# A change to a kernel

A Trainium2 kernel in Tile. Each change is traced through the code before it is run; then its result is given, and at the end why.

## The inputs

From the reference program:

~~~python
D_MODEL = 1024
BATCH = 1
SEQ = 256
DEPTH = 1
HEAD_DIM = 64
DSA_HEADS = 16
DSA_KV_DIM = 64
IDX_HEADS = 8
IDX_DIM = 32
DSA_TOPK = 256
NSA_HEADS = 16
NSA_KV_HEADS = 2
NSA_GROUP = NSA_HEADS // NSA_KV_HEADS
CMP_BLOCK = 32
CMP_STRIDE = 16
SEL_BLOCK = 64
SEL_TOPN = 4
WINDOW = 512
SSD_INNER = 2 * D_MODEL
SSD_HEAD_DIM = 64
SSD_HEADS = SSD_INNER // SSD_HEAD_DIM
SSD_GROUPS = 4
SSD_HPG = SSD_HEADS // SSD_GROUPS
SSD_STATE = 128
SSD_CONV_DIM = SSD_INNER + 2 * SSD_GROUPS * SSD_STATE
CONV_WIDTH = 4
SSD_CHUNK = 128
D_FF = 4 * D_MODEL
Q_BLOCK = 128
EPS = 1e-6
NEG = -1e30
IN_SPLITS = (DSA_HEADS * HEAD_DIM, DSA_KV_DIM, DSA_KV_DIM, IDX_HEADS * IDX_DIM, IDX_DIM, IDX_HEADS,
             NSA_HEADS * HEAD_DIM, 6 * NSA_KV_HEADS * HEAD_DIM, 3 * NSA_HEADS,
             SSD_INNER, SSD_CONV_DIM, SSD_HEADS, 3 * D_MODEL)
D_IN = sum(IN_SPLITS)
DEPTH_2 = 2
EPS_RMS = 1e-6
EPS_LN = 1e-5
W_CONV = D_MODEL
CONV_K = 31
W_POOL = D_MODEL
POOL_WINDOWS = (2, 4, 8, 16)
def setup_inputs(seed=0):
    out = dict(first_inputs(seed))
    for name, value in second_inputs(seed + 1).items():
        if name != "x":
            out[name + "_2"] = value
    return out
def setup_inputs(seed=0):
    import zlib
    import numpy as np
    out = dict(_drawn_inputs(seed))
    spreads = {}
    factors = {'dsa_q_norm': 8.0,
     'dsa_k_norm': 8.0,
     'nsa_q_norm': 8.0,
     'nsa_k_norm': 8.0,
     'nsa_cmp_pos': 8.0,
     'ssd_conv_b': 3.809,
     'ssd_d': 6.833,
     'ssd_norm_g': 5.202,
     'norm2_g': 3.207,
     'norm_even_2': 7.798,
     'conv_a_b_2': 61.642,
     'ln_a_g_2': 64.0,
     'ln_a_b_2': 64.0,
     'pool_b_2': 31.372,
     'pool_scale_2': 2.826,
     'norm_odd_2': 39.04,
     'conv_c_b_2': 36.08,
     'b_rg_2': 195.674,
     'b_ig_2': 64.0,
     'final_norm_2': 23.088}
    for name, (base, spread) in spreads.items():
        noise = np.random.default_rng([zlib.crc32(name.encode()), seed]).standard_normal(out[name].shape)
        drawn = base * np.exp(spread * noise) if base else spread * noise
        out[name] = jnp.asarray(drawn.astype(out[name].dtype))
    for name, factor in factors.items():
        out[name] = (out[name] * factor).astype(out[name].dtype)
    return out
~~~

## The kernel

This version passes the check below. Parts that the changes do not touch are left out, as marked.

~~~python
from collections import deque
from contextlib import ExitStack
import numpy as np
import concourse.bass as bass
import concourse.tile as tile
from concourse import mybir
import concourse._compat as _compat
def _quiet(msg, *args, **kwargs):
    pass
_compat.warn_once_per_call_stack = _quiet
try:
    bass._b.log.warn_once_per_call_stack = _quiet
except Exception:
    pass
_compat.log.warn_once_per_call_stack = _quiet
F32 = mybir.dt.float32
F32R = mybir.dt.float32r
BF = mybir.dt.bfloat16
I32 = mybir.dt.int32
AF = mybir.ActivationFunctionType
OP = mybir.AluOpType
AX = mybir.AxisListType
P = 128
T = 256
D = 1024
BIG = -1e30
EPS = 1e-6
EPS_LN = 1e-5
_O = {}
# ... lines 30 to 34 left out
def _r(name, a, b):
    return np.arange(_O[name] + a, _O[name] + b)
XTOK = [("dv", 64), ("iw", 8), ("vs", 128), ("vw", 128), ("ng", 48), ("sdt", 32)]
XO = {}
# ... lines 39 to 42 left out
NX = _off
SLOT_HEADS = [j + 8 * s for j in range(8) for s in range(2)]
# ... lines 45 to 57 left out
CH = 1024
def pack_weights(i):
    out = []
    def w_chunk(m, cols):
        out.append(m[:, cols].reshape(8, P, P).transpose(1, 0, 2).reshape(P, CH))
    def x_chunks(m, cols, nk=8):
        n = len(cols)
        for k in range(0, nk, 2):
            b = np.zeros((P, 2, 512), np.float32)
            b[:, :, :n] = m[k * P:(k + 2) * P][:, cols].reshape(2, P, n).transpose(1, 0, 2)
            out.append(b.reshape(P, CH))
    def o_chunks(m):
        for k in range(m.shape[0] // P):
            out.append(m[k * P:(k + 1) * P])
# ... lines 72 to 106 left out
            w_chunk(we, base * D + np.arange(t * P, t * P + P))
    wo = i["w_out_even_2"][0]
    o_chunks(wo[D:])
    o_chunks(wo[:D])
    wi = i["w_in_odd_2"][0]
    for t in range(24):
        w_chunk(wi, np.arange(t * P, t * P + P))
    o_chunks(i["w_out_odd_2"][0])
    return np.stack(out)
FF_LAG = 3
VEC = {}
def _vec_layout():
    o = 0
    for n, w in (("scw", 96), ("scb", 24), ("sng", 16), ("dk", 1), ("dq", 1), ("nq", 1), ("nk", 3), ("pos", 32),
                 ("caw", 248), ("cab", 8), ("lng", 8), ("lnb", 8), ("pb", 8), ("psc", 8),
                 ("ccw", 48), ("ccb", 12), ("brg", 12), ("big", 12), ("lam", 12)):
        VEC[n] = (o, o + w)
        o += w
    return o
NVEC = _vec_layout()
def pack_vec(i):
    v = np.zeros((P, NVEC), np.float32)
    def put(n, a):
        v[:, VEC[n][0]:VEC[n][1]] = a
    order = list(range(16, 24)) + list(range(16))
    tiles = lambda a: a.reshape(-1, P).T
    cw = i["ssd_conv_w"][0].reshape(4, 24, P)[:, order]
    put("scw", cw.transpose(2, 1, 0).reshape(P, 96))
    put("scb", i["ssd_conv_b"][0].reshape(24, P)[order].T)
    put("sng", tiles(i["ssd_norm_g"][0]))
    for n, a in (("dk", i["dsa_k_norm"][0]), ("dq", i["dsa_q_norm"][0]), ("nq", i["nsa_q_norm"][0])):
        put(n, np.concatenate([a, a])[:, None])
    put("nk", np.concatenate([i["nsa_k_norm"][0]] * 2, axis=1).T)
    put("pos", i["nsa_cmp_pos"][0].reshape(2, 16, 2, 64).transpose(2, 3, 0, 1).reshape(P, 32))
    put("caw", i["conv_a_w_2"][0].reshape(31, 8, P).transpose(2, 1, 0).reshape(P, 248))
    for n, a in (("cab", "conv_a_b_2"), ("lng", "ln_a_g_2"), ("lnb", "ln_a_b_2"), ("pb", "pool_b_2"),
                 ("psc", "pool_scale_2"), ("ccb", "conv_c_b_2"), ("brg", "b_rg_2"), ("big", "b_ig_2"),
                 ("lam", "lru_lambda_2")):
        put(n, tiles(i[a][0]))
    put("ccw", i["conv_c_w_2"][0].reshape(4, 12, P).transpose(2, 1, 0).reshape(P, 48))
    return v
ROWS = ["norm1_g", "norm2_g", "norm_even_2", "norm_odd_2", "final_norm_2"]
def pack_rows(i):
    g = np.stack([i[n].reshape(D) for n in ROWS])
    s = np.stack([i[n].reshape(32) for n in ("ssd_dt_bias", "ssd_a_log", "ssd_d")]).reshape(1, 96)
    return g, s
def pack_small(i):
    cw = i["nsa_cmp_w"][0].reshape(2, 16, P, 64).transpose(0, 2, 1, 3)
    cw = np.concatenate([np.concatenate([cw[0], cw[0]], axis=2).reshape(P, 2048), cw[1].reshape(P, 1024)], axis=1)
    pw = i["pool_w_2"][0].reshape(4, 2, P, 256).transpose(2, 0, 1, 3).reshape(P, 2048)
    rg = i["w_rg_2"][0].transpose(1, 0, 2).reshape(P, 1536)
    ig = i["w_ig_2"][0].transpose(1, 0, 2).reshape(P, 1536)
    return cw, pw, rg, ig
CON = {}
def _con_layout():
    o = 0
    for n, w in (("id", 128), ("tri", 128), ("cm", 128), ("sm", 128), ("bo", 128), ("bo2", 2),
                 ("va", 32), ("vm", 32), ("rc", 64)):
        CON[n] = (o, o + w)
        o += w
    return o
NCON = _con_layout()
def consts():
    c = np.zeros((P, NCON), np.float32)
    def put(n, a):
        c[:, CON[n][0]:CON[n][1]] = a
    r = np.arange(P)
    put("id", np.eye(P))
    put("tri", r[:, None] <= r[None, :])
    put("cm", np.where(r[None, :] > r[:, None], BIG, 0.0))
    put("sm", np.where(r[:, None] > r[None, :], BIG, 0.0))
    put("bo", (r[:, None] // 64) == (r[None, :] // 64))
    put("bo2", ((r[:, None] // 64) == np.arange(2)[None, :]) / 64.0)
    t = np.arange(2)[None, :, None] * P + r[:, None, None]
    n = np.arange(16)[None, None, :]
    vis = (16 * n + 31 <= t) & (n < 15)
    put("va", np.where(vis, 0.0, BIG).reshape(P, 32))
    put("vm", vis.reshape(P, 32))
    rc = np.stack([1.0 / np.minimum(np.arange(1, 17), w) for w in (2, 4, 8, 16)])
    put("rc", np.broadcast_to(rc.reshape(1, 64), (P, 64)))
    return c
def body(tc, x, wst, vec, gains, rows, con, cmpw, poolw, rgw, igw, out, dbg=None):
    nc = tc.nc
    PE, V, A, G, SY = nc.tensor, nc.vector, nc.scalar, nc.gpsimd, nc.sync
    nch = wst.shape[0]
    with ExitStack() as ctx:
        pool = lambda name, bufs, **k: ctx.enter_context(tc.tile_pool(name=name, bufs=bufs, **k))
        cst = pool("cst", 1)
        wp = pool("wp", 4)
        act = pool("act", 1)
        sm = pool("sm", 2)
        psum = pool("ps", 1, space=bass.MemoryType.PSUM)
        ctx.enter_context(tc.manual_schedule())
        def dump(name, ap):
            if dbg and name in dbg:
                d = dbg[name]
                if ap.dtype == F32R:
                    ap = ap.bitcast(F32)
                SY.dma_start(d, ap)
        WB, RB, LOOK = 4, 4, 2
        raw, spl = {}, {}
        shapes = {}
        st = {"load": 0, "split": 0, "get": 0, "lo": 0}
        def shape_of(c):
            return shapes.get(c, (1, CH))
        def load_to(c):
            while st["load"] <= min(c, nch - 1):
                i = st["load"]
                t = wp.tile([P, CH], F32, name="raw", tag="raw", bufs=RB)
                SY.dma_start(t, wst[i])
                raw[i] = t
                st["load"] += 1
        lo_pool = {"n": 0, "of": 1}
        def split_to(c):
            while st["split"] <= min(c, nch - 1):
                i = st["split"]
                load_to(i)
                h = wp.tile([P, CH], F32R, name="whi", tag="whi", bufs=WB)
                l = wp.tile([P, CH], F32R, name="wlo", tag="wlo", bufs=WB)
                w = raw.pop(i)
                A.activation(h, w, AF.Copy)
                st["lo"] += lo_pool["n"]
                if st["lo"] >= lo_pool["of"]:
                    st["lo"] -= lo_pool["of"]
                    G.tensor_tensor(l, w, h.bitcast(F32), op=OP.subtract)
                else:
                    V.tensor_tensor(l, w, h.bitcast(F32), op=OP.subtract)
                spl[i] = (h, l)
                st["split"] += 1
                load_to(i + RB)
        def chunk(nk):
            c = st["get"]
            split_to(c + LOOK)
            st["get"] += 1
            h, l = spl.pop(c)
            v = lambda t: t.rearrange("p (k n) -> p k n", k=nk)
            return v(h), v(l)
        side = deque()
        later = deque()
        def tick(n=1):
            for _ in range(len(later)):
                later.popleft()()
            for _ in range(n):
                while side:
                    try:
                        next(side[0])
                        break
                    except StopIteration:
                        side.popleft()
        def drain(upto=None):
            while later:
                later.popleft()()
            while side and (upto is None or upto in side):
                try:
                    next(side[0])
                except StopIteration:
                    side.popleft()
        rate = {"n": 1}
        con_t = cst.tile([P, NCON], F32, name="con_t")
        vec_t = cst.tile([P, NVEC], F32, name="vec_t")
        row_t = cst.tile([P, 96], F32, name="row_t")
        x_sb = cst.tile([P, 2, D], F32, name="x_sb")
        for m in range(2):
            SY.dma_start(x_sb[:, m], x[m * P:(m + 1) * P])
        A.dma_start(con_t, con)
        def gain(i):
            g = act.tile([P, D], F32, name="gain", tag="gain")
            A.dma_start(g, gains[i:i + 1].to_broadcast([P, D]))
            return g
        g_next = gain(0)
        load_to(2)
        A.dma_start(vec_t, vec)
        A.dma_start(row_t, rows.to_broadcast([P, 96]))
        C = lambda n: con_t[:, CON[n][0]:CON[n][1]]
        ident = C("id")
        tri = C("tri")
        def vv(n, i=0, h=slice(0, P)):
            return vec_t[h, VEC[n][0] + i:VEC[n][0] + i + 1]
        idb = cst.tile([P, P], BF, name="idb")
        cmb = cst.tile([P, P], BF, name="cmb")
        smb = cst.tile([P, P], BF, name="smb")
        ones = cst.tile([P, P], F32, name="ones")
        V.tensor_copy(idb, ident)
        V.tensor_copy(cmb, C("cm"))
        V.tensor_copy(smb, C("sm"))
        G.memset(ones, 1.0)
        def f8(i):
            return act.tile([P, 2048], F32, name=f"f{i}", tag=f"f{i}")
        def f9(i):
            return act.tile([P, 2304], F32, name=f"f{i}", tag=f"f{i}")
        def yt():
            return act.tile([P, 8, T], F32R, name="yT", tag="yT", bufs=4)
        def t2(dt=F32):
            return act.tile([P, 512], dt, name="t2", tag="t2", bufs=6)
        def g4():
            return act.tile([P, D], F32, name="g4", tag="g4", bufs=2)
        nsm = {}
        def s(w, tag, dt=F32, bufs=1):
            return sm.tile([P, w], dt, name=tag, tag=tag, bufs=bufs)
        mm_ps = lambda n=512: psum.tile([P, n], F32, name="mm", tag="mm", bufs=4)
        sc_ps = lambda: psum.tile([P, 512], F32, name="sc", tag="sc", bufs=2)
        tp_ps = lambda: psum.tile([P, 512], F32, name="tp", tag="tp", bufs=1)
        o_ps = lambda: psum.tile([P, 512], F32, name="o", tag="o", bufs=1)
        def rsqrt(xa, w, tag):
            y = s(w, tag + "y")
            a = s(40, "nwa")[:, 0:w]
            h = s(40, "nwh", I32)[:, 0:w]
            V.tensor_scalar(h, xa.bitcast(I32), 1, None, op0=OP.logical_shift_right)
            V.tensor_scalar(y.bitcast(I32), h, -1, 1597463007, op0=OP.mult, op1=OP.add)
            for _ in range(3):
                V.scalar_tensor_tensor(a, y, -0.5, y, op0=OP.mult, op1=OP.mult)
                V.tensor_tensor(a, a, xa, op=OP.mult)
                V.scalar_tensor_tensor(y, a, 1.5, y, op0=OP.add, op1=OP.mult)
            return y
        def split_act(src, hi, lo, scale=None, eng=None):
            if scale is None:
                A.activation(hi, src, AF.Copy)
                (eng or V).tensor_tensor(lo, src, hi.bitcast(F32), op=OP.subtract)
            else:
                A.activation(hi, src, AF.Copy, scale=scale)
                V.scalar_tensor_tensor(lo, src, scale, hi.bitcast(F32), op0=OP.mult, op1=OP.subtract)
        def mm3(ps, ah, al, bh, bl, first, last):
            PE.matmul(ps, lhsT=ah, rhs=bh, start=first, stop=False)
            PE.matmul(ps, lhsT=ah, rhs=bl, start=False, stop=False)
            PE.matmul(ps, lhsT=al, rhs=bh, start=False, stop=last)
        def w_tile(ps, xh, xl, ntick=1):
            wh, wl = chunk(8)
            for k in range(8):
                mm3(ps, wh[:, k], wl[:, k], xh[:, k], xl[:, k], k == 0, k == 7)
                if k == 3:
                    tick(rate["n"])
        def x_group(ah, al, nk, n):
            ps = [mm_ps() for _ in range(2)]
            for c in range(nk // 2):
                wh, wl = chunk(2)
                for kk in range(2):
                    k = 2 * c + kk
                    for m in range(2):
                        r = slice(m * P, m * P + P)
                        mm3(ps[m][:, :n], ah(k)[:, r], al(k)[:, r], wh[:, kk, :n], wl[:, kk, :n],
                            k == 0, k == nk - 1)
# ... lines 348 to 350 left out
        def o_chunk(ps, ah, al, first, last):
            wh, wl = chunk(2)
            for m in range(2):
                r = slice(m * P, m * P + P)
                for h in range(2):
                    mm3(ps[2 * m + h], ah[:, r], al[:, r], wh[:, h], wl[:, h], first, last)
        def rms_stats(m, w=D):
            junk = g4()
            ssq = s(1, "ssq")
            A.activation(junk, x_sb[:, m], AF.Square, accum_out=ssq)
            V.tensor_scalar(ssq, ssq, 1.0 / w, EPS, op0=OP.mult, op1=OP.add)
            return rsqrt(ssq, 1, "rn")
        def norm_T(gt, nxt):
            hh = act.tile([P, 8, T], F32R, name="hh", tag="hh")
            hl = act.tile([P, 8, T], F32R, name="hl", tag="hl")
            for m in range(2):
                rs = rms_stats(m)
                for h in range(2):
# ... lines 369 to 375 left out
                    d = (slice(None), slice(4 * h, 4 * h + 4), slice(m * P, m * P + P))
                    split_act(pv, hh[d], hl[d])
            g = gain(nxt)
            return hh, hl, g
        def to_T(src, hi, lo, k0, m, ps=None, eng=None):
            ps = ps if ps is not None else tp_ps()
            for k in range(4):
                PE.transpose(ps[:, k * P:k * P + P], src[:, k * P:k * P + P], ident)
            pv = ps.rearrange("p (k t) -> p k t", k=4)
            d = (slice(None), slice(k0, k0 + 4), slice(m * P, m * P + P))
            split_act(pv, hi[d], lo[d])
        hh, hl, g_next = norm_T(g_next, 1)
        hk = lambda k: hh[:, k]
# ... lines 389 to 393 left out
        ksw = act.tile([P, 512], F32, name="ksw", tag="btok").rearrange("p (i t) -> p i t", i=2)
# ... lines 395 to 399 left out
        def q_evac(ps, dst, key, j):
            A.activation(dst, ps, AF.Copy)
            sq = act.tile([P, T], F32, name="sq", tag="sq", bufs=2)
            A.activation(sq, ps, AF.Square)
            def stats():
                tp = tp_ps()
                for m in range(2):
                    PE.matmul(tp[:, 2 * m:2 * m + 2], lhsT=sq[:, m * P:m * P + P], rhs=C("bo2"),
                              start=True, stop=True)
                V.tensor_scalar(ssq_q[key][:, :, 2 * j:2 * j + 2], tp[:, 0:4].rearrange("p (m s) -> p m s", m=2),
                                EPS, None, op0=OP.add)
            later.append(stats)
        def stat_tile(key, w):
            t = s(2 * w, "ssq_" + key, bufs=1)
            ssq_q[key] = t.rearrange("p (m w) -> p m w", m=2)
            return t
        ssn = stat_tile("n", 20)
        ssd_ = stat_tile("d", 18)
        for i in range(4):
            ps = mm_ps(T)
            w_tile(ps, hh, hl)
            if i < 2:
                A.activation(kv_raw[:, i * T:(i + 1) * T], ps, AF.Copy)
            else:
                q_evac(ps, ksw[:, i - 2], "n", 6 + i)
# ... lines 425 to 445 left out
        for i in range(2):
# ... lines 447 to 449 left out
            for g in range(2):
                V.tensor_tensor(blk[i][:, :, g, 0:15], src[:, :, g],
                                pos[:, :, None].to_broadcast([P, 16, 15]), op=OP.add)
        for j in range(8):
            ps = mm_ps(T)
# ... lines 455 to 457 left out
        xt = act.tile([P, 2, NX], F32, name="xt", tag="xt")
        ps = x_group(hk, lk, 8, NX)
        XS = lambda n, w: slice(XO[n], XO[n] + w)
        for m in range(2):
            A.activation(xt[:, m], ps[m][:, :NX], AF.Copy)
            A.activation(xt[:, m, XS("ng", 48)], ps[m][:, XS("ng", 48)], AF.Sigmoid)
        gate = [xt[:, m, XS("ng", 48)].rearrange("p (b h) -> p b h", b=3) for m in range(2)]
        tick()
        def k_fold(rt, col, raw_k, kz, kg, qg, two):
# ... lines 467 to 470 left out
            for m in range(2):
                rm = rb[:, m * P:m * P + P]
                V.tensor_copy(rm.rearrange("p (g e) -> p g e", g=2),
                              rt[:, m, col:col + 2][:, :, None].to_broadcast([P, 2, 64]))
                PE.matmul(tp[:, m * P:m * P + P], lhsT=rm, rhs=ident, start=True, stop=True)
            for g in range(2):
                h = slice(g * 64, g * 64 + 64)
                V.scalar_tensor_tensor(kz[h, g], raw_k[h], gk[h], tp[h, 0:T], op0=OP.mult, op1=OP.mult)
        def attention(qT, rqv, jobs):
            n = len(jobs)
            PT, PB, O = {}, {}, {}
            for i in range(n + 3):
                if i < n:
# ... lines 484 to 486 left out
                    PE.matmul(ps, lhsT=qT[:, j * T + m * P:j * T + m * P + P], rhs=kz[:, :, 0:nk],
                              start=True, stop=False)
                    mask(ps, m)
                    mx = s(2, "mx", bufs=3)
# ... lines 491 to 498 left out
                if 0 <= i - 2 < n:
# ... lines 500 to 508 left out
                    if i % 2:
                        A.activation(pt, tp[:, :2 * nb * P], AF.Copy)
                    else:
                        V.tensor_copy(pt, tp[:, :2 * nb * P])
# ... lines 513 to 528 left out
        def causal(ps, m):
            PE.matmul(ps[:, :, m * P:m * P + P], lhsT=idb, rhs=cmb[:, None, :].to_broadcast([P, 2, P]),
                      start=False, stop=True)
        yTn, yTnl = yt(), yt()
        yTd, yTdl = yt(), yt()
        def nsa():
# ... lines 535 to 537 left out
            yield
            k_fold(rqv, 16, ksw[:, 0], kzs, vv("nk", 1), vv("nq"), True)
            yield
            k_fold(rqv, 18, ksw[:, 1], kzw, vv("nk", 2), vv("nq"), True)
            yield
            cps = sc_ps()
# ... lines 544 to 556 left out
            for g in range(2):
                V.tensor_copy(vrv[:, g, :, 0:15], vps[0:64, None, g * 15:g * 15 + 15].to_broadcast([64, 4, 15]))
            yield
            vps = sc_ps()
            for g in range(2):
                PE.matmul(vps[:, g * 64:g * 64 + 64], lhsT=vr[0:64, g * P:g * P + P], rhs=ident[0:64, 0:64],
                          start=True, stop=True)
            yield
            for g in range(2):
# ... lines 566 to 568 left out
            tp = tp_ps()
            PE.matmul(tp[:, 0:30], lhsT=C("bo"), rhs=csq, start=True, stop=True)
            cs = s(30, "cs")
            V.tensor_scalar(cs, tp[:, 0:30], 1.0 / 64, EPS, op0=OP.mult, op1=OP.add)
# ... lines 573 to 584 left out
            for m in range(2):
                cps = sc_ps()
                sv = cps[:, 0:256].rearrange("p (j g n) -> p j g n", j=8, g=2)
                for j in range(8):
                    PE.matmul(sv[:, j], lhsT=qn[:, j * T + m * P:j * T + m * P + P], rhs=ckz,
                              start=True, stop=True)
                pc = t2()
                pcs.append(pc)
                pv = pc.rearrange("p (h n) -> p h n", h=16)
                G.memset(pc, 0.0)
                for g in range(2):
                    V.tensor_tensor(pv[:, 8 * g:8 * g + 8, 0:15], sv[:, :, g, 0:15],
                                    rqv[:, m, g:16:2][:, :, None].to_broadcast([P, 8, 15]), op=OP.mult)
                pw = pv[:, :, 0:15]
                V.tensor_tensor(pw, pw, va[:, m, 0:15][:, None, :].to_broadcast([P, 16, 15]), op=OP.add)
                mx = s(16, "cmx")
                V.tensor_reduce(mx, pw, axis=AX.X, op=OP.max)
                V.tensor_tensor(pw, pw, mx[:, :, None].to_broadcast([P, 16, 15]), op=OP.subtract)
                yield
                A.activation(pw, pw, AF.Exp)
                su = s(16, "csu")
                V.tensor_reduce(su, pw, axis=AX.X, op=OP.add)
                V.tensor_tensor(pw, pw, vm[:, m, 0:15][:, None, :].to_broadcast([P, 16, 15]), op=OP.mult)
                ri = s(16, "cri")
                V.reciprocal(ri, su)
# ... lines 610 to 616 left out
                pt = t2()
                A.activation(pt, tp, AF.Copy)
                yield
                for g in range(2):
                    o = o_ps()
                    for b in range(2):
                        PE.matmul(o[:, b * 256:b * 256 + 256],
                                  lhsT=pt[:, (2 * g + b) * P:(2 * g + b + 1) * P], rhs=vbd[g],
                                  start=True, stop=True)
                    V.tensor_tensor(y[m].rearrange("p (j g e) -> p j g e", g=2, e=64)[:, :, g],
                                    o.rearrange("p (j e) -> p j e", j=8),
                                    cf[:, 8 * g:8 * g + 8][:, :, None].to_broadcast([P, 8, 64]), op=OP.mult)
                    yield
            dump("ycmp0", y[0])
            dump("ycmp1", y[1])
            jobs = []
            for m in range(2):
                for b, kz, vo in ((1, kzs, "vs"), (2, kzw, "vw")):
                    sums = s(16, "sums", bufs=4)
                    def vf(si, kb, vo=vo):
                        return xt[:, kb, XO[vo] + si * 64:XO[vo] + si * 64 + 64]
                    def done(m, hf, o, b=b, sums=sums):
                        r = slice(8 * hf, 8 * hf + 8)
                        cf = s(8, "cf")
                        V.reciprocal(cf, sums[:, r])
                        V.tensor_tensor(cf, cf, gate[m][:, b, r], op=OP.mult)
                        tmp = t2()
                        V.tensor_tensor(tmp.rearrange("p (h e) -> p h e", h=8),
                                        o.rearrange("p (h e) -> p h e", h=8),
                                        cf[:, :, None].to_broadcast([P, 8, 64]), op=OP.mult)
                        yy = y[m][:, hf * 512:hf * 512 + 512]
                        G.tensor_tensor(yy, yy, tmp, op=OP.add)
# ... lines 649 to 659 left out
        dkr = act.tile([P, 512], F32, name="dkr", tag="cbt")[:, 0:T]
        for i in range(4):
# ... lines 662 to 665 left out
            elif i == 1:
                for r in range(4):
                    A.activation(ikz[r * 32:r * 32 + 32, r], ps[r * 32:r * 32 + 32], AF.Copy)
            else:
                A.activation(iqT[:, i - 2], ps, AF.Copy)
            tick(rate["n"])
        def index():
            for m in range(2):
                nk = P * (m + 1)
                ia = idxa[m][:, :nk]
                for i in range(2):
                    for hp in range(2):
                        ps = sc_ps()[:, :2 * nk].rearrange("p (s k) -> p s k", s=2)
                        PE.matmul(ps, lhsT=iqT[:, i, m * P:m * P + P], rhs=ikz[:, 2 * hp:2 * hp + 2, 0:nk],
                                  start=True, stop=True)
                        rl = t2()[:, :2 * nk].rearrange("p (s k) -> p s k", s=2)
                        A.activation(rl, ps, AF.Relu)
# ... lines 683 to 690 left out
                d = ia[:, m * P:m * P + P]
                V.tensor_tensor(d, d, C("cm"), op=OP.add)
                wk = t2()[:, :nk]
                m8 = s(8, "m8")
                src = ia
                for r in range(8):
                    V.max(out=m8, in_=src)
                    V.match_replace(out=wk, in_to_replace=m8, in_values=src, imm_value=-3e38)
                    src = wk
                    if r % 3 == 2:
                        yield
                V.tensor_scalar(wk, wk, -2e38, BIG, op0=OP.is_gt, op1=OP.mult)
                mb = dmask[m]
                if m:
                    V.tensor_copy(mb[:, 0:P], wk[:, 0:P])
                V.tensor_tensor(mb[:, m * P:m * P + P], wk[:, m * P:m * P + P], C("cm"), op=OP.add)
                yield
        dmask = [cst.tile([P, P * (m + 1)], BF, name=f"dmask{m}") for m in range(2)]
        side.append(index())
        def dsa():
            rqd = rsqrt(ssd_, 36, "rd")
            rqv = rqd.rearrange("p (m w) -> p m w", m=2)
            yield
            k_fold(rqv, 16, dkr, kzd, vv("dk"), vv("dq"), False)
            yield
            jobs = []
            y = [g4(), g4()]
            def mask(ps, m):
                nk = P * (m + 1)
                PE.matmul(ps, lhsT=idb, rhs=dmask[m][:, None, :].to_broadcast([P, 2, nk]),
                          start=False, stop=True)
            def vf(si, kb):
                return xt[:, kb, XO["dv"]:XO["dv"] + 64]
            for m in range(2):
                sums = s(16, "sums", bufs=4)
                def done(m, hf, o, sums=sums):
                    r = slice(8 * hf, 8 * hf + 8)
                    cf = s(8, "cf")
                    V.reciprocal(cf, sums[:, r])
                    V.tensor_tensor(y[m][:, hf * 512:hf * 512 + 512].rearrange("p (h e) -> p h e", h=8),
                                    o.rearrange("p (h e) -> p h e", h=8),
                                    cf[:, :, None].to_broadcast([P, 8, 64]), op=OP.mult)
                for j in range(8):
                    jobs.append((m, j, kzd, mask, vf, sums, done))
# ... lines 735 to 741 left out
        qd_t = None
        for j in range(8):
            ps = mm_ps(T)
            w_tile(ps, hh, hl)
            if j == 0:
                qd_t = f8(0)
            q_evac(ps, qd_t[:, j * T:(j + 1) * T], "d", j)
            tick(rate["n"])
        drain_later = [later.popleft()() for _ in range(len(later))]
        dsa_g = dsa()
        side.append(dsa_g)
        def conv4(dst, ps, w, b):
            A.activation(dst, ps, AF.Identity, bias=b, scale=w(3))
            for sh in range(1, 4):
                V.scalar_tensor_tensor(dst[:, sh:], ps[:, :T - sh], w(3 - sh), dst[:, sh:],
                                       op0=OP.mult, op1=OP.add)
        xbc = []
        for j in range(24):
            if j % 8 == 0:
                if j == 16:
                    drain(nsa_g)
                xbc.append(f8(1 + j // 8))
            ps = mm_ps(T)
            w_tile(ps, hh, hl)
            conv4(xbc[-1][:, (j % 8) * T:(j % 8 + 1) * T], ps, lambda k: vv("scw", j * 4 + k), vv("scb", j))
            if j % 8 == 7:
                A.activation(xbc[-1], xbc[-1], AF.Silu)
                dump(f"xbc{j // 8}", xbc[-1])
            tick(rate["n"])
        drain(dsa_g)
        bct = xbc[0].rearrange("p (j t) -> p j t", j=8)
        xst = [xbc[1 + i // 8][:, (i % 8) * T:(i % 8 + 1) * T] for i in range(16)]
        ysd = [f9(4)[:, 0:2048], f9(5)[:, 0:2048]]
        hin = f8(0).rearrange("p (g c) -> p g c", g=4)
        def ssd_small():
            u = s(64, "dtu", bufs=1)
            uv = u.rearrange("p (m h) -> p m h", m=2)
            V.tensor_tensor(uv, xt[:, :, XS("sdt", 32)], row_t[:, None, 0:32].to_broadcast([P, 2, 32]), op=OP.add)
            e = s(64, "dte", bufs=1)
            V.scalar_tensor_tensor(e, u, -1.0, u, op0=OP.mult, op1=OP.max)
            dt_ = softplus(u, e, 64, "dt")
            an = s(32, "an", bufs=1)
            A.activation(an, row_t[:, 32:64], AF.Exp)
            da = s(64, "da", bufs=1)
            V.scalar_tensor_tensor(da.rearrange("p (m h) -> p m h", m=2), dt_.rearrange("p (m h) -> p m h", m=2), -1.0,
                                   an[:, None, :].to_broadcast([P, 2, 32]), op0=OP.mult, op1=OP.mult)
            tp = tp_ps()
            PE.matmul(tp[:, 0:64], lhsT=tri, rhs=da, start=True, stop=True)
            PE.matmul(tp[:, 64:96], lhsT=ones, rhs=da[:, 0:32], start=True, stop=True)
            nac = s(64, "nac", bufs=1)
            V.tensor_scalar(nac, tp[:, 0:64], -1.0, None, op0=OP.mult)
            eac = s(32, "eac", bufs=1)
            A.activation(eac, tp[:, 32:64], AF.Exp)
            dec = s(32, "dec", bufs=1)
            V.tensor_tensor(dec, tp[:, 64:96], nac[:, 0:32], op=OP.add)
            A.activation(dec, dec, AF.Exp)
            return dt_, da, nac, eac, dec
        def softplus(u, e, w, tag):
            A.activation(e, e, AF.Exp, scale=-1.0)
            r = s(64, "spr", bufs=1)[:, 0:w]
            z = s(64, "spz", bufs=1)[:, 0:w]
            V.tensor_scalar(r, e, 2.0, None, op0=OP.add)
            V.reciprocal(r, r)
            V.tensor_tensor(z, e, r, op=OP.mult)
            V.tensor_tensor(r, z, z, op=OP.mult)
            V.tensor_scalar(e, r, 2.0 / 17, 2.0 / 15, op0=OP.mult, op1=OP.add)
            for q in (13, 11, 9, 7, 5, 3, 1):
                V.tensor_tensor(e, e, r, op=OP.mult)
                V.tensor_scalar(e, e, 2.0 / q, None, op0=OP.add)
            V.tensor_tensor(e, e, z, op=OP.mult)
            V.scalar_tensor_tensor(e, u, 0.0, e, op0=OP.max, op1=OP.add)
            return e
        def ssd():
            dt_, da, nac, eac, dec = ssd_small()
            dump("dt", dt_)
            yield
            b3 = lambda a: a[:, :, None].to_broadcast([P, 8, 64])
            v3 = lambda a: a.rearrange("p (h e) -> p h e", h=8)
            btok = act.tile([P, 512], F32, name="btok", tag="btok")
            for m in range(2):
                r = slice(m * P, m * P + P)
                sc = sc_ps()
                for g in range(4):
                    PE.matmul(sc[:, g * P:g * P + P], lhsT=bct[:, g, r], rhs=bct[:, 4 + g, r], start=True, stop=True)
                cbt = act.tile([P, 512], F32, name="cbt", tag="cbt")
                A.activation(cbt, sc, AF.Copy)
                if m == 0:
                    tp = tp_ps()
                    for g in range(4):
                        PE.transpose(tp[:, g * P:g * P + P], bct[:, g, r], ident)
                    A.activation(btok, tp, AF.Copy)
                yield
                for g in range(4):
                    hs = slice(m * 32 + g * 8, m * 32 + g * 8 + 8)
                    h8 = slice(g * 8, g * 8 + 8)
                    tp = tp_ps()
                    for k in range(4):
                        PE.transpose(tp[:, k * P:k * P + P], xst[4 * g + k][:, r], ident)
                    xdt = t2()
                    ys = ysd[m][:, g * 512:g * 512 + 512]
                    V.tensor_tensor(v3(xdt), v3(tp), b3(dt_[:, hs]), op=OP.mult)
                    V.tensor_tensor(v3(ys), v3(tp), b3(row_t[:, 64 + g * 8:72 + g * 8]), op=OP.mult)
                    if m == 0:
                        xdd = t2()
                        G.tensor_tensor(v3(xdd), v3(xdt), b3(dec[:, h8]), op=OP.mult)
                    yield
                    ms = []
                    for q in range(2):
                        sc = sc_ps()
                        s4 = sc.rearrange("p (h i) -> p h i", h=4)
                        PE.matmul(s4, lhsT=idb, rhs=smb[:, None, :].to_broadcast([P, 4, P]), start=True, stop=False)
                        for h in range(4):
                            c = m * 32 + g * 8 + q * 4 + h
                            PE.matmul(s4[:, h], lhsT=da[:, c:c + 1].to_broadcast([P, P]), rhs=tri,
                                      start=False, stop=h == 3)
                        e = t2()
                        ev = e.rearrange("p (h i) -> p h i", h=4)
                        for h in range(4):
                            c = m * 32 + g * 8 + q * 4 + h
                            A.activation(ev[:, h], s4[:, h], AF.Exp, bias=nac[:, c:c + 1])
                        V.tensor_tensor(ev, ev, cbt[:, None, g * P:g * P + P].to_broadcast([P, 4, P]), op=OP.mult)
                        ms.append(ev)
                        yield
                    if m == 0:
                        sc = sc_ps()
                        PE.matmul(sc, lhsT=btok[:, g * P:g * P + P], rhs=xdd, start=True, stop=True)
                        A.activation(hin[:, g], sc, AF.Copy)
                    else:
                        sc = sc_ps()
                        PE.matmul(sc, lhsT=bct[:, 4 + g, r], rhs=hin[:, g], start=True, stop=True)
                        tmp = t2()
                        V.tensor_tensor(v3(tmp), v3(sc), b3(eac[:, h8]), op=OP.mult)
                        G.tensor_tensor(ys, ys, tmp, op=OP.add)
                    yield
                    o = o_ps()
                    for h in range(8):
                        PE.matmul(o[:, h * 64:h * 64 + 64], lhsT=ms[h // 4][:, h % 4], rhs=xdt[:, h * 64:h * 64 + 64],
                                  start=True, stop=True)
                    V.tensor_tensor(ys, ys, o, op=OP.add)
                    yield
        ssd_g = ssd()
        side.append(ssd_g)
        mix = f8(6).rearrange("p (m d) -> p m d", m=2)
        def gates(h):
            ps = x_group(hk, lk, 8, 512)
            g = g4()
            for m in range(2):
                A.activation(g[:, m * 512:m * 512 + 512], ps[m], AF.Sigmoid)
            tick(rate["n"])
            return g
        for b, (yh, yl) in enumerate(((yTd, yTdl), (yTn, yTnl))):
            for h in range(2):
                g = gates(h)
                ps = x_group(lambda k: yh[:, k], lambda k: yl[:, k], 8, 512)
                for m in range(2):
                    d = mix[:, m, h * 512:h * 512 + 512]
                    gm = g[:, m * 512:m * 512 + 512]
                    if b == 0:
                        V.tensor_tensor(d, ps[m], gm, op=OP.mult)
                    else:
                        tmp = t2()
                        V.tensor_tensor(tmp, ps[m], gm, op=OP.mult)
                        G.tensor_tensor(d, d, tmp, op=OP.add)
                tick(rate["n"])
        gt = [gates(0), gates(1)]
        drain(ssd_g)
        dump("ys0", ysd[0])
        dump("ys1", ysd[1])
        dump("mix1", mix)
        ssy = s(8, "ssy", bufs=1)
        syh = [yt(), yt()]
        syl = [yt(), yt()]
        def z_side(g):
            for m in range(2):
                for k in range(0, 4, 2):
                    tp = tp_ps()
                    for kk in range(2):
                        c = (4 * g + k + kk) * P
                        PE.transpose(tp[:, kk * P:kk * P + P], ysd[m][:, c:c + P], ident)
                    for kk in range(2):
                        f = 4 * g + k + kk
                        d = (slice(None), f % 8, slice(m * P, m * P + P))
                        split_act(tp[:, kk * P:kk * P + P], syh[f // 8][d], syl[f // 8][d], scale=vv("sng", f))
                    yield
        for g in range(4):
# ... lines 927 to 942 left out
        mh = act.tile([P, 8, T], F32R, name="hh", tag="hh")
        ml = act.tile([P, 8, T], F32R, name="hl", tag="hl")
        def mix_T(h):
            for m in range(2):
                to_T(mix[:, m, h * 512:h * 512 + 512], mh, ml, 4 * h, m)
                yield
# ... lines 949 to 967 left out
        for t in range(32 + FF_LAG):
            if t < 32:
# ... lines 970 to 973 left out
                r = act.tile([P, T], F32, name="sq", tag="sq", bufs=2)
# ... lines 975 to 985 left out
        def add_out(acc):
            for m in range(2):
                for h in range(2):
                    d = x_sb[:, m, h * 512:h * 512 + 512]
                    V.tensor_tensor(d, d, acc[2 * m + h], op=OP.add)
# ... lines 991 to 994 left out
        PW = 30 + T
# ... lines 996 to 1005 left out
        def conv31(k):
            u = up[:, k]
            d = cva[:, k]
            A.activation(d, u[:, 30:30 + T], AF.Identity, bias=vv("cab", k), scale=vv("caw", k * 31 + 30))
            for tap in range(30):
                V.scalar_tensor_tensor(d, u[:, tap:tap + T], vv("caw", k * 31 + tap), d, op0=OP.mult, op1=OP.add)
                if tap % 3 == 2:
                    yield
            if k == 0:
                mean_ps["o"] = o_ps()
            PE.matmul(mean_ps["o"][:, 0:T], lhsT=ones, rhs=d, start=k == 0, stop=k == 7)
        def ln():
            mu = act.tile([P, T], F32, name="sq", tag="sq", bufs=2)
            A.activation(mu, mean_ps["o"][:, 0:T], AF.Copy, scale=1.0 / D)
            vps = o_ps()
            for k in range(8):
# ... lines 1022 to 1026 left out
            rs = act.tile([P, T], F32, name="sq", tag="sq", bufs=2)
# ... lines 1028 to 1030 left out
            for k in range(8):
# ... lines 1032 to 1034 left out
                V.tensor_tensor(d, d, ag[:, k], op=OP.mult)
                split_act(d, eh[0][:, k], el[0][:, k])
                yield
        av = {}
        rate["n"] = 2
        for t in range(8):
# ... lines 1041 to 1045 left out
            sg = act.tile([P, T], F32, name="sq", tag="sq", bufs=2)
# ... lines 1047 to 1050 left out
        def pools():
            for g, n in enumerate((1, 2, 3, 4)):
# ... lines 1053 to 1068 left out
                hv = hd.rearrange("p (k t) -> p k t", k=2)
                V.tensor_tensor(hv, cur[:, :, 16:32], rc[:, None, :].to_broadcast([P, 2, 16]), op=OP.mult)
                V.tensor_tensor(hv, hv, d[:, :, 0:16], op=OP.subtract)
                V.scalar_tensor_tensor(d[:, :, 16:], cur[:, :, 32:], 1.0 / w, d[:, :, 16:], op0=OP.mult, op1=OP.subtract)
                V.tensor_copy(d[:, :, 0:16], hv)
                yield
        for t in range(8):
            ps = mm_ps(T)
            w_tile(ps, hh, hl)
            A.activation(bv[:, t, 16:], ps, AF.Copy)
            tick(rate["n"])
        pools_g = pools()
# ... lines 1081 to 1094 left out
        for e in range(8):
# ... lines 1096 to 1101 left out
            V.scalar_tensor_tensor(d, ps, vv("pb", e), d, op0=OP.add, op1=OP.mult)
            split_act(d, eh[1][:, e], el[1][:, e], scale=vv("psc", e))
        drain()
        side.append(ln())
# ... lines 1106 to 1135 left out
        def lru(k0):
            R, I, Aa = g4(), g4(), f8(6)
            v = lambda a, i: a[:, i * T:(i + 1) * T]
            for i in range(4):
                k = k0 + i
                sc = sc_ps()
                PE.matmul(sc[:, 0:T], lhsT=rgt[:, k * P:k * P + P], rhs=at(xc, k), start=True, stop=True)
                PE.matmul(sc[:, T:2 * T], lhsT=igt[:, k * P:k * P + P], rhs=at(xc, k), start=True, stop=True)
                A.activation(v(R, i), sc[:, 0:T], AF.Sigmoid, bias=vv("brg", k))
                A.activation(v(I, i), sc[:, T:2 * T], AF.Sigmoid, bias=vv("big", k))
                yield
            th = Aa[:, 1024:2048]
# ... lines 1148 to 1164 left out
        def fin(k0):
            for i in range(4):
                k = k0 + i
                d = at(sg_, k)
                V.tensor_tensor(d, d, at(xc, k), op=OP.mult)
                split_act(d, oh[k // 8][:, k % 8], ol[k // 8][:, k % 8])
                yield
        for k in range(12):
# ... lines 1173 to 1201 left out
def host_arrays(inputs):
    i = {k: np.asarray(v) for k, v in inputs.items()}
    g, srow = pack_rows(i)
    cw, pw, rg, ig = pack_small(i)
    a = dict(x=i["x"].reshape(T, D), wst=pack_weights(i), vec=pack_vec(i), gains=g, rows=srow, con=consts(),
             cmpw=cw, poolw=pw, rgw=rg, igw=ig)
    return {k: np.ascontiguousarray(v) for k, v in a.items()}
def kernel(**inputs):
    import concourse.bacc as _bacc
    from concourse.bass_utils import run_bass_kernel_spmd as _run
    arr = host_arrays(inputs)
    nc = _bacc.Bacc("TRN2", target_bir_lowering=False, num_devices=1)
    feeds, args = {}, {}
    for n, a in arr.items():
        feeds["in_" + n] = a
        args[n] = nc.dram_tensor("in_" + n, a.shape, mybir.dt.from_np(a.dtype), kind="ExternalInput").ap()
    args["out"] = nc.dram_tensor("out_0", (T, D), F32, kind="ExternalOutput").ap()
# ... lines 1219 to 1223 left out
~~~

## The check

Each version is built for the chip and then run in the instruction-level simulator with its race detector on. The run must end, and the outputs must be finite and agree with the reference within bounds. A version can fail by a data race, a semaphore race, a deadlock, NaN or inf, wrong values, a read of memory that it has not written, or a refusal by the build. The simulator fills memory that was never written with NaN and refuses most reads of bytes that still belong to an earlier tile. Tile gives a tile its slot at its first write; tiles of one tag take their slots in the order in which the code first writes them, while other ready work may be reordered; a deadlock over slots is found when the kernel is built.

## Change 1, to the kernel above

~~~diff
--- before.py
+++ after.py
@@ -160,7 +160,7 @@
 CON = {}
 def _con_layout():
     o = 0
-    for n, w in (("id", 128), ("tri", 128), ("cm", 128), ("sm", 128), ("bo", 128), ("bo2", 2),
+    for n, w in (("id", 128), ("tri", 128), ("cm", 128), ("bo", 128), ("bo2", 2),
                  ("va", 32), ("vm", 32), ("rc", 64)):
         CON[n] = (o, o + w)
         o += w
@@ -174,7 +174,6 @@
     put("id", np.eye(P))
     put("tri", r[:, None] <= r[None, :])
     put("cm", np.where(r[None, :] > r[:, None], BIG, 0.0))
-    put("sm", np.where(r[:, None] > r[None, :], BIG, 0.0))
     put("bo", (r[:, None] // 64) == (r[None, :] // 64))
     put("bo2", ((r[:, None] // 64) == np.arange(2)[None, :]) / 64.0)
     t = np.arange(2)[None, :, None] * P + r[:, None, None]
@@ -196,7 +195,6 @@
         act = pool("act", 1)
         sm = pool("sm", 2)
         psum = pool("ps", 1, space=bass.MemoryType.PSUM)
-        ctx.enter_context(tc.manual_schedule())
         def dump(name, ap):
             if dbg and name in dbg:
                 d = dbg[name]
@@ -284,11 +282,11 @@
             return vec_t[h, VEC[n][0] + i:VEC[n][0] + i + 1]
         idb = cst.tile([P, P], BF, name="idb")
         cmb = cst.tile([P, P], BF, name="cmb")
-        smb = cst.tile([P, P], BF, name="smb")
+        trr = cst.tile([P, P], F32R, name="trr")
         ones = cst.tile([P, P], F32, name="ones")
         V.tensor_copy(idb, ident)
         V.tensor_copy(cmb, C("cm"))
-        V.tensor_copy(smb, C("sm"))
+        V.tensor_copy(trr, C("tri"))
         G.memset(ones, 1.0)
         def f8(i):
             return act.tile([P, 2048], F32, name=f"f{i}", tag=f"f{i}")
@@ -795,7 +793,10 @@
             dec = s(32, "dec", bufs=1)
             V.tensor_tensor(dec, tp[:, 64:96], nac[:, 0:32], op=OP.add)
             A.activation(dec, dec, AF.Exp)
-            return dt_, da, nac, eac, dec
+            dah = s(64, "dah", F32R)
+            dal = s(64, "dal", F32R)
+            split_act(da, dah, dal)
+            return dt_, dah, dal, nac, eac, dec
         def softplus(u, e, w, tag):
             A.activation(e, e, AF.Exp, scale=-1.0)
             r = s(64, "spr", bufs=1)[:, 0:w]
@@ -812,7 +813,7 @@
             V.scalar_tensor_tensor(e, u, 0.0, e, op0=OP.max, op1=OP.add)
             return e
         def ssd():
-            dt_, da, nac, eac, dec = ssd_small()
+            dt_, dah, dal, nac, eac, dec = ssd_small()
             dump("dt", dt_)
             yield
             b3 = lambda a: a[:, :, None].to_broadcast([P, 8, 64])
@@ -824,7 +825,8 @@
                 for g in range(4):
                     PE.matmul(sc[:, g * P:g * P + P], lhsT=bct[:, g, r], rhs=bct[:, 4 + g, r], start=True, stop=True)
                 cbt = act.tile([P, 512], F32, name="cbt", tag="cbt")
-                A.activation(cbt, sc, AF.Copy)
+                V.tensor_tensor(cbt.rearrange("p (g i) -> p g i", g=4), sc.rearrange("p (g i) -> p g i", g=4),
+                                tri[:, None, :].to_broadcast([P, 4, P]), op=OP.mult)
                 if m == 0:
                     tp = tp_ps()
                     for g in range(4):
@@ -849,17 +851,19 @@
                     for q in range(2):
                         sc = sc_ps()
                         s4 = sc.rearrange("p (h i) -> p h i", h=4)
-                        PE.matmul(s4, lhsT=idb, rhs=smb[:, None, :].to_broadcast([P, 4, P]), start=True, stop=False)
                         for h in range(4):
                             c = m * 32 + g * 8 + q * 4 + h
-                            PE.matmul(s4[:, h], lhsT=da[:, c:c + 1].to_broadcast([P, P]), rhs=tri,
-                                      start=False, stop=h == 3)
+                            PE.matmul(s4[:, h], lhsT=dah[:, c:c + 1].to_broadcast([P, P]), rhs=trr,
+                                      start=True, stop=False)
+                            PE.matmul(s4[:, h], lhsT=dal[:, c:c + 1].to_broadcast([P, P]), rhs=trr,
+                                      start=False, stop=True)
                         e = t2()
                         ev = e.rearrange("p (h i) -> p h i", h=4)
                         for h in range(4):
                             c = m * 32 + g * 8 + q * 4 + h
                             A.activation(ev[:, h], s4[:, h], AF.Exp, bias=nac[:, c:c + 1])
-                        V.tensor_tensor(ev, ev, cbt[:, None, g * P:g * P + P].to_broadcast([P, 4, P]), op=OP.mult)
+                        V.scalar_tensor_tensor(ev, ev, 3e38, cbt[:, None, g * P:g * P + P].to_broadcast([P, 4, P]),
+                                               op0=OP.min, op1=OP.mult)
                         ms.append(ev)
                         yield
                     if m == 0:
~~~

### Trace

1. The hunks in order.
- `_con_layout` drops `("sm", 128)`; NCON goes from 770 to 642 columns.
- `consts` drops `put("sm", ...)`.
- `ctx.enter_context(tc.manual_schedule())` goes, so the scheduler orders the instructions.
- `smb` (bf16, 256 B per partition) becomes `trr` (F32R, 512 B), copied from `C("tri")`.
- `ssd_small` adds tags `dah` and `dal` (64 F32R each, one buffer), filled by `split_act`, and returns six values.
- `ssd` unpacks six values.
- `cbt` is evacuated from `sc` by VectorE with a multiply by `tri`.
- The decay bank `s4` loses its mask matmul; each head gets two F32R matmuls with their own start and stop.
- The product with `cbt` becomes `scalar_tensor_tensor` with min 3e38, then mult.

2. Constant offsets. 128+128+128+128+2+32+32+64 = 642. Every access goes through `CON[n]`, and `con.shape` comes from `consts()`, which uses the same `NCON`. The printed users are `id`, `tri`, `cm`, `bo`, `bo2`, `va`, `vm`, and `rc`. No printed line still names `C("sm")` or `smb`. Some lines of `nsa`, `attention` and `pools` are left out and are not guessed at. The DMA `A.dma_start(con_t, con)` has matching shapes.

3. Arithmetic without the mask. With start on the first matmul, `s4[j, h, i]` = sum over k of (dah+dal)[k,c] * tri[k,i]. `tri[k,i]` is 1 for k <= i, so every partition j holds ac[i]. The bias `nac[:, c:c+1]` is -ac[j], so `ev` is exp(ac[i]-ac[j]). Previously the mask put -1e30 where j > i, making exp zero there. Now those places hold exp of a non-negative number, since da = -dt*exp(a_log) is negative and ac falls. Does something zero them? `cbt[j, g, i]` is now multiplied by `tri[j,i]`, which is 0 for j > i and 1 for j <= i. The orientations agree: partition j is the source token in both. `cbt` comes from `lhsT=bct[:, g, r]`, so its partition is the B token. The masked set is identical.

4. Can the unmasked half become NaN? For j > i the exponent can reach the sum of up to 127 values of |da|. If it exceeds about 88, Exp overflows to inf, and inf * 0 would be NaN. The changed line reads `ev, 3e38, cbt..., op0=OP.min, op1=OP.mult`. The min runs first: inf becomes 3e38, a finite fp32 value, and 3e38 * 0 = 0. The zeros of `cbt` are exact if `sc` is finite. On the kept side the exponent is at most about 0, so min changes nothing. No NaN reaches `ms`. An inf may sit in `e` between the activation and the VectorE instruction; the size of `ssd_a_log` and `ssd_dt_bias` is not printed, so whether it does is open. Whether an intermediate inf alone counts also stays a residual risk; it cannot reach an output.

5. Precision. `A.activation(dah, da, Copy)` rounds to F32R and `dal = da - dah` keeps the remainder. `trr` holds 0 and 1, exact in any rounding. The sum thus carries about the same accuracy as the hi/lo weight split in `mm3`. `nac` still comes from the fp32 `lhsT=tri, rhs=da`; the two cumulative sums differ only by small rounding, so the diagonal is close to exp(0) = 1. No wrong value follows.

6. PSUM groups. `s4` covers 4*128 = 512 fp32, one bank. Trip h=0: start at columns 0-127, then an accumulate with stop. Trip h=1: start at 128-255. The Trainium skill's PSUM page says a `first_mm` clears bits over the whole bank but leaves data. At h=1 the bits of columns 0-127 go, but head 0 has had both its matmuls. The last trip, h=3, is the same. If head 1's start slid between head 0's pair, head 0's second matmul would overwrite with the `dal` part. Can the freed scheduler do that? Tile's bank-level tracking gives two TensorE instructions on one tile queue order, and the skill states that matmuls start and complete in program order. The pair stays together. The ScalarE reads of `s4` come after, with waits from the same tracker.

7. Operand legality.
- `dah[:, c:c+1].to_broadcast([P, P])` with `trr`: both operands are F32R, contraction 128, output 128 fp32 columns. The step-0 stationary was already formed with `da` in fp32; the Trainium skill does not say that F32R forbids it. This is a small residual risk.
- `c` runs from 0 to 63 over m, g, q, h: at m=1, g=3, q=1, h=3 it is 32+24+4+3 = 63, inside 64.
- `cbt` evacuation: one PSUM input (`sc`) and one SBUF input (`tri`), within the PSUM limit of one tensor input.
- `min` then `mult` with an fp32 immediate: both tensors in SBUF, starting at partition 0, so no quadrant mismatch. Output onto `ev` in place uses identical addresses.

8. Writers before readers. `trr` is written by `V.tensor_copy(trr, C("tri"))` after `con_t` arrives. `dah` and `dal` are fully written over 64 columns, from a `da` whose 64 columns are all written. They have one buffer and one writing each, since `ssd_small` runs once, so no slot rotation arises.

9. Removal of the manual schedule. Could slots deadlock? Tiles of a tag take slots in code order. Take the earliest unscheduled instruction in code order: any tile whose slot it needs is earlier in its tag, and, in this kernel, its accessors also come earlier. Later tiles of the tag cannot have jumped in. So that instruction can always go. This covers `raw`, `whi`, `wlo` (4 each), `mm` (4), `sc` (2), `t2` (6). The new lines allocate no extra `sc` or `t2`. With `ms` holding two `t2`, plus `xdt`, `xdd` or `tmp`, at most four or five of six are held in ssd.

10. Are orderings lost that only manual order gave? Data edges on tiles are tracked from accesses, and Tile emits all semaphores. The printed DMAs, apart from the one in `dump`, which needs `dbg`, read kernel inputs that nothing writes. No printed pair lacks a tile dependency.

11. Space. Changes: con_t -512, smb -256, trr +512, dah and dal +512; net +256 B per partition. A printed-tile sum (weights 49152, yT 32768, f0-f6 59392, cst about 16 KiB, t2 12288, hh/hl 16384, and others) is about 207600 B before the `sm` tags, against roughly 212992 B. The small tags add perhaps 3-4 KB, and left-out tiles prevent a true total. The margin could be thin, so 256 B remains a possible refusal but no printed line shows it.

12. Weighing. No certain fault was found. The riskiest new access is the VectorE read of `ev` holding possible overflow, closed by `op0=OP.min` ahead of the multiply with the exact zeros in `cbt`. Next come the unknown space margin and the freed scheduler. The forecast is that the version passes, with a transient inf or a build refusal as the main alternatives.

Verdict before the run: it passes the check (chance of passing: 68 in 100).

### Result

The version produced NaN or inf.

~~~text
NonfiniteError: dt.float32@sc_3449_set+256:[[512, 128], [1, 128]]_acted has 109 nonfinite elements, 0.665283203125%
~~~

## Trying a fix

Step 4 of the trace left this open: a transient inf in `e`. The message's +256 with 128 by 128 elements is head 2 of an `sc` bank after `AF.Exp`; 109 of 16384 are nonfinite. The exponent needs a bound before `Exp`; `op0=OP.min` acts after it.

~~~diff
--- before.py
+++ after.py
@@ -860,7 +860,8 @@
                         e = t2()
                         ev = e.rearrange("p (h i) -> p h i", h=4)
-                        for h in range(4):
-                            c = m * 32 + g * 8 + q * 4 + h
-                            A.activation(ev[:, h], s4[:, h], AF.Exp, bias=nac[:, c:c + 1])
+                        c = m * 32 + g * 8 + q * 4
+                        V.tensor_tensor(ev, s4, nac[:, c:c + 4][:, :, None].to_broadcast([P, 4, P]), op=OP.add)
+                        V.tensor_scalar(ev, ev, 0.0, None, op0=OP.min)
+                        A.activation(ev, ev, AF.Exp)
                         V.scalar_tensor_tensor(ev, ev, 3e38, cbt[:, None, g * P:g * P + P].to_broadcast([P, 4, P]),
                                                op0=OP.min, op1=OP.mult)
~~~

The bias is now added and capped at 0 before `Exp`, so every result lies between 0 and 1. Kept entries have exponents at or below 0 apart from rounding, and `tri` in `cbt` still zeroes the others. No tile is added; the addition has one PSUM input and uses printed broadcast forms. The remaining risk is a race or wrong values from the freed schedule or the F32R pairs, which the early stop may have hidden. Chance of passing: 85 in 100.

The patched version passed the check.

The run confirms that no activation result is nonfinite once the exponent is capped, and the outputs agree; the patched version was not run on a chip. The patch removes the inf itself and keeps the mask matmul out. It gives up the bias folded into the activation: VectorE adds it and caps the sum. `op0=OP.min` with 3e38 is left without effect. The freed schedule was not tested alone.

## Why change 1 failed

The deciding rule is that the activation's own result must be finite. The check lists NaN or inf among its failures without limiting them to the outputs, and the message names a value ending `_acted`. `op0=OP.min` and the zeros of `tri` in `cbt` act after that result exists.

Before the change, the `smb` matmul put -1e30 on the j > i half ahead of `Exp`, so that half came out as 0.

On a chip (not run), the clamp turns inf into 3e38, and the product with an exact zero is 0, so likely only the checker objects.

The trace in hindsight. Step 4 found the overflow but went wrong in weighing it: "No NaN reaches `ms`" follows from the min, yet does not make the activation's own result finite. It left "Whether an intermediate inf alone counts" as a residual risk. Step 12 repeated the error: "closed by `op0=OP.min`" rests on a later VectorE instruction.

The sizes of `ssd_a_log` and `ssd_dt_bias` are not printed. Still, the added `3e38` clamp suggests that overflow was expected, and the removed `smb` matmul was what kept every exponent at about 0 or below.

Step 11's "about 207600 B" is only partly itemised, so its total cannot be recounted; its net +256 B recounts correctly, and the build accepted the space. Step 6's "The pair stays together" rests on the queue order that Tile gives two TensorE instructions on one tile; the pass shows that the order emitted there gave right values. Step 9's deadlock argument assumes more about the scheduler than is printed, though the patched version, which also lacks `manual_schedule`, met no deadlock.

To carry over. When a change moves a mask from before an `Exp` to after it, check how large the exponent can grow on the masked part. A later min and multiply by zero do not satisfy a checker that tests the activation's own result for finiteness.
